# A change to a kernel

A Trainium2 kernel in Tile. Each change is traced through the code before it is run; then its result is given, and at the end why.

## The reference

~~~python
import jax, jax.numpy as jnp
from jax import lax
import numpy as np
D_MODEL = 1024
BATCH = 1
SEQ = 2048
DEPTH = 1
CHUNK = 64
Q_BLOCK = 128
N_HEADS = 8
D_LATENT = D_MODEL // 8
V_HEAD_DIM = 64
ATTN_WIDTH = N_HEADS * V_HEAD_DIM
IDX_HEADS = 8
IDX_DIM = 64
TOPK_MAX = 256
POOL_WINDOWS = (2, 4, 8, 16)
N_POOL_GROUPS = 4
POOL_WIDTH = D_MODEL // 2
POOL_GROUP = POOL_WIDTH // N_POOL_GROUPS
ROPE_THETA = 500000.0
ROPE_FRACTION = 4
D_FF = 11 * D_MODEL // 4
CONV_WIDTH = 3
LN_EPS = 1e-5
ALPHA = (2.0 * DEPTH) ** 0.25
BETA = (8.0 * DEPTH) ** -0.25
PROJ_SIZES = (N_HEADS * D_LATENT,
              D_LATENT,
              IDX_HEADS * IDX_DIM,
              IDX_HEADS,
              IDX_DIM,
              POOL_WIDTH,
              2 * D_MODEL)
PROJ_WIDTH = sum(PROJ_SIZES)
PROJ_SPLITS = tuple(int(v) for v in np.cumsum(PROJ_SIZES)[:-1])
kernel_name = "hybrid_sparse_pool_convffn_deepnorm"
def layer_norm(x, g, b):
    xf = x.astype(jnp.float32)
    mu = jnp.mean(xf, axis=-1, keepdims=True)
    var = jnp.mean(jnp.square(xf - mu), axis=-1, keepdims=True)
    return ((xf - mu) * lax.rsqrt(var + LN_EPS)).astype(x.dtype) * g + b
def rope_cos_sin(positions, dim):
    half = dim // ROPE_FRACTION // 2
    inv_freq = ROPE_THETA ** (-jnp.arange(half, dtype=jnp.float32) / half)
    ang = positions.astype(jnp.float32)[..., None] * inv_freq
    return jnp.cos(ang), jnp.sin(ang)
def apply_partial_rope(x, cos, sin):
    half = cos.shape[-1]
    r = 2 * half
    if x.ndim == 4:
        cos, sin = cos[:, :, None, :], sin[:, :, None, :]
    cos, sin = cos.astype(x.dtype), sin.astype(x.dtype)
    x1, x2 = x[..., :half], x[..., half:r]
    return jnp.concatenate([x1 * cos - x2 * sin, x2 * cos + x1 * sin, x[..., r:]], axis=-1)
def sparse_indexed_attention(q, k_lat, v_lat, q_idx, w_idx, k_idx):
    B, S, H, DL = q.shape
    topk = min(TOPK_MAX, S // 4)
    n_blocks = S // Q_BLOCK
    key_chunk = jnp.arange(S) // CHUNK
    attn_scale = DL ** -0.5
    idx_scale = IDX_DIM ** -0.5
    head_w_scale = IDX_HEADS ** -0.5
    gather = jax.vmap(lambda table, ids: table[ids])
    def one_block(blk):
        start = blk * Q_BLOCK
        qb = lax.dynamic_slice_in_dim(q, start, Q_BLOCK, axis=1)
        qib = lax.dynamic_slice_in_dim(q_idx, start, Q_BLOCK, axis=1)
        wib = lax.dynamic_slice_in_dim(w_idx, start, Q_BLOCK, axis=1)
        q_chunk = (start + jnp.arange(Q_BLOCK)) // CHUNK
        admissible = key_chunk[None, :] <= q_chunk[:, None]
        rel = jax.nn.relu(jnp.einsum('bqhd,bsd->bqhs', qib, k_idx).astype(jnp.float32) * idx_scale)
        idx_score = jnp.einsum('bqh,bqhs->bqs', wib.astype(jnp.float32) * head_w_scale, rel)
        idx_score = jnp.where(admissible[None], idx_score, -jnp.inf)
        _, sel = lax.top_k(idx_score, topk)
        valid = (sel // CHUNK) <= q_chunk[None, :, None]
        k_sel = gather(k_lat, sel)
        v_sel = gather(v_lat, sel)
        s = jnp.einsum('bqhd,bqkd->bqhk', qb, k_sel).astype(jnp.float32) * attn_scale
        s = jnp.where(valid[:, :, None, :], s, -jnp.inf)
        p = jax.nn.softmax(s, axis=-1).astype(v_sel.dtype)
        return jnp.einsum('bqhk,bqkd->bqhd', p, v_sel)
    out = lax.map(one_block, jnp.arange(n_blocks))
    return jnp.transpose(out, (1, 0, 2, 3, 4)).reshape(B, S, H, DL)
def multiscale_pool(u, w_pool, pool_scale):
    B, S, _ = u.shape
    cs = jnp.cumsum(u.astype(jnp.float32), axis=1)
    t = jnp.arange(S)
    means = []
    for g, w in enumerate(POOL_WINDOWS):
        csg = cs[..., g * POOL_GROUP:(g + 1) * POOL_GROUP]
        lagged = jnp.pad(csg, ((0, 0), (w, 0), (0, 0)))[:, :S]
        count = jnp.minimum(t + 1, w).astype(jnp.float32)[None, :, None]
        means.append((csg - lagged) / count)
    pooled = jnp.concatenate(means, axis=-1).astype(u.dtype) - u
    grouped = pooled.reshape(B, S, N_POOL_GROUPS, POOL_GROUP)
    mixed = jnp.einsum('bsgc,gcd->bsgd', grouped, w_pool).reshape(B, S, POOL_WIDTH)
    return mixed * pool_scale
def conv_ffn(x, conv_w, conv_b, w_up, w_down):
    h = x @ w_up
    h = lax.conv_general_dilated(h, conv_w[:, None, :], window_strides=(1,),
                                 padding=[(CONV_WIDTH - 1, 0)],
                                 dimension_numbers=('NWC', 'WIO', 'NWC'),
                                 feature_group_count=2 * D_FF) + conv_b
    gate, val = jnp.split(h, 2, axis=-1)
    return (jax.nn.silu(gate) * val) @ w_down
def setup_inputs(seed: int = 0) -> dict:
    key = jax.random.key(seed)
    ks = jax.random.split(key, 18)
    def nrm(k, shape, scale):
        return jax.random.normal(k, shape, jnp.float32) * scale
    x = nrm(ks[0], (BATCH, SEQ, D_MODEL), 1.0)
    offsets = jax.random.randint(ks[1], (BATCH, 1), 0, 4096, dtype=jnp.int32)
    positions = (offsets + jnp.arange(SEQ, dtype=jnp.int32)[None, :]).astype(jnp.int32)
    return {
        "x": x,
        "positions": positions,
        "w_in": nrm(ks[2], (DEPTH, D_MODEL, PROJ_WIDTH), D_MODEL ** -0.5),
        "w_uv": nrm(ks[3], (DEPTH, N_HEADS, D_LATENT, V_HEAD_DIM), D_LATENT ** -0.5),
        "w_attn_branch": nrm(ks[4], (DEPTH, ATTN_WIDTH, D_MODEL), ATTN_WIDTH ** -0.5),
        "w_pool": nrm(ks[5], (DEPTH, N_POOL_GROUPS, POOL_GROUP, POOL_GROUP), POOL_GROUP ** -0.5),
        "pool_scale": 1.0 + nrm(ks[6], (DEPTH, POOL_WIDTH), 0.1),
        "w_pool_branch": nrm(ks[7], (DEPTH, POOL_WIDTH, D_MODEL), POOL_WIDTH ** -0.5),
        "w_out": nrm(ks[8], (DEPTH, D_MODEL, D_MODEL), BETA * D_MODEL ** -0.5),
        "ln1_g": 1.0 + nrm(ks[9], (DEPTH, D_MODEL), 0.02),
        "ln1_b": nrm(ks[10], (DEPTH, D_MODEL), 0.02),
        "conv_w": nrm(ks[11], (DEPTH, CONV_WIDTH, 2 * D_FF), CONV_WIDTH ** -0.5),
        "conv_b": nrm(ks[12], (DEPTH, 2 * D_FF), 0.01),
        "w_ffn_up": nrm(ks[13], (DEPTH, D_MODEL, 2 * D_FF), D_MODEL ** -0.5),
        "w_ffn_down": nrm(ks[14], (DEPTH, D_FF, D_MODEL), BETA * D_FF ** -0.5),
        "ln2_g": 1.0 + nrm(ks[15], (DEPTH, D_MODEL), 0.02),
        "ln2_b": nrm(ks[16], (DEPTH, D_MODEL), 0.02),
    }
def reference(x, positions, w_in, w_uv, w_attn_branch, w_pool, pool_scale, w_pool_branch,
              w_out, ln1_g, ln1_b, conv_w, conv_b, w_ffn_up, w_ffn_down, ln2_g, ln2_b):
    B, S, _ = x.shape
    cos_q, sin_q = rope_cos_sin(positions, D_LATENT)
    cos_i, sin_i = rope_cos_sin(positions, IDX_DIM)
    for l in range(DEPTH):
        proj = x @ w_in[l]
        q, c_kv, q_idx, w_idx, k_idx, pool_in, gate_logits = jnp.split(proj, PROJ_SPLITS, axis=-1)
        q = apply_partial_rope(q.reshape(B, S, N_HEADS, D_LATENT), cos_q, sin_q)
        k_lat = apply_partial_rope(c_kv, cos_q, sin_q)
        q_idx = apply_partial_rope(q_idx.reshape(B, S, IDX_HEADS, IDX_DIM), cos_i, sin_i)
        k_idx = apply_partial_rope(k_idx, cos_i, sin_i)
        attn = sparse_indexed_attention(q, k_lat, c_kv, q_idx, w_idx, k_idx)
        attn = jnp.einsum('bshd,hde->bshe', attn, w_uv[l]).reshape(B, S, ATTN_WIDTH)
        branch_a = attn @ w_attn_branch[l]
        branch_b = multiscale_pool(pool_in, w_pool[l], pool_scale[l]) @ w_pool_branch[l]
        gate_a, gate_b = jnp.split(jax.nn.sigmoid(gate_logits), 2, axis=-1)
        mixed = (gate_a * branch_a + gate_b * branch_b) @ w_out[l]
        x = layer_norm(ALPHA * x + mixed, ln1_g[l], ln1_b[l])
        ffn = conv_ffn(x, conv_w[l], conv_b[l], w_ffn_up[l], w_ffn_down[l])
        x = layer_norm(ALPHA * x + ffn, ln2_g[l], ln2_b[l])
    return x
_drawn_inputs = setup_inputs
def setup_inputs(seed=0):
    import zlib
    import numpy as np
    out = dict(_drawn_inputs(seed))
    spreads = {}
    factors = {'ln1_g': 2.723, 'ln1_b': 2.801, 'conv_b': 8.0, 'ln2_g': 2.865, 'ln2_b': 2.858}
    for name, (base, spread) in spreads.items():
        noise = np.random.default_rng([zlib.crc32(name.encode()), seed]).standard_normal(out[name].shape)
        drawn = base * np.exp(spread * noise) if base else spread * noise
        out[name] = __import__('jax').numpy.asarray(drawn.astype(out[name].dtype))
    for name, factor in factors.items():
        out[name] = (out[name] * factor).astype(out[name].dtype)
    return out
~~~

## The kernel

This version passes the check below. Parts that the changes do not touch are left out, as marked.

~~~python
import math
from contextlib import ExitStack
import concourse.bass as bass
import concourse.tile as tile
from concourse import mybir
from concourse.masks import make_identity
from concourse._compat import with_exitstack
F32 = mybir.dt.float32
F32R = mybir.dt.float32r
BF16 = mybir.dt.bfloat16
F16 = mybir.dt.float16
I32 = mybir.dt.int32
AF = mybir.ActivationFunctionType
OP = mybir.AluOpType
PSUM = bass.MemoryType.PSUM
S, D = 2048, 1024
P = 128
NB = S // P
G = 512
NG = S // G
RB = G // P
DC = D // P
H, DL, VD = 8, 128, 64
IH, ID = 8, 64
TOPK = 256
PW = 512
WINDOWS = (2, 4, 8, 16)
HALO = 16
DFF = 2816
NF = DFF // P
EPS = 1e-5
ALPHA = 2.0 ** 0.25
C_Q, C_KV, C_IDX, C_POOL, C_GA, C_GB = 0, 1024, 1024, 1736, 2248, 3272
W_IDX = 712
ROT = 16
FREQS = [500000.0 ** (-i / ROT) for i in range(ROT)]
TWO_PI = (6.28125, 0.0019350051879882812, 3.019813448190689e-07, 1.0253376273028358e-11)
MAGIC = 12582912.0
PI32 = 3.1415925
NEG = -3e38
MASKED = -1e30
ULP = 0.6 * 2.0 ** -23
SCALE = DL ** -0.5
SPLIT = (0, 256, 448, 448, 640, 768, 896, 1024)
LAG = 2
LEAD = 2.5
SLACK = 3.0
NPRE = 2
OFF = (4,)
PB = 0
FW = ()
DG = 2
DQ = 0
MS = 'vector'
FIN = 1
GROUPS = ((0, 1), (2,), (3,))
P1AT = (2, 2)
P1N = 1
NFIRST = 1
FINE = "fine"
PAUSE = "pause"
GRAIN = 1
RATE = 0.75
CAP = 1.5
EARLY = 2
SWITCH = "A--"
NSH = (12, 4)
TAIL = ("DPP", "A--", "APV", "D--", "A--", "D--", "A--", "D--")
SCAN = 1.04
def drain(gen):
    for _ in gen:
        pass
class Clocks:
    def __init__(self):
        self.pe = self.dve = self.act = self.pool = 0.0
        self.work = {"dve": 0.0, "act": 0.0, "pool": 0.0}
    def slowest(self):
        return max(self.dve, self.act)
    def backlog(self):
        return self.slowest() - self.pe
class Paced:
    def __init__(self, engine, which, clocks):
        self._e, self._w, self._c = engine, which, clocks
    def __getattr__(self, name):
        f = getattr(self._e, name)
        if not callable(f) or name == "dma_start":
            return f
        def call(*args, **kw):
# ... lines 89 to 112 left out
    def __init__(self, nc, clocks):
        self.tensor = Paced(nc.tensor, "pe", clocks)
        self.vector = Paced(nc.vector, "dve", clocks)
        self.scalar = Paced(nc.scalar, "act", clocks)
        self.gpsimd = Paced(nc.gpsimd, "pool", clocks)
        self.sync = nc.sync
class Share:
    def __init__(self, gen, steps, of):
        self.gen, self.rate, self.credit, self.done = gen, steps / of, 0.0, False
    def tick(self):
        self.credit += self.rate
        while self.credit > 0 and not self.done:
            self.credit -= 1
            self.step()
    def step(self):
        try:
            next(self.gen)
        except StopIteration:
            self.done = True
    def flush(self):
        while not self.done:
            self.step()
class Weights:
    def __init__(self, k, specs, pool=True, first=False):
        self.k, self.specs, self.pool, self.first = k, specs, pool, first
        self.raw, self.parts, self.off = {}, {}, ()
    def load(self, i):
        if i < len(self.specs) and i not in self.raw:
            tiles = []
            for ap in self.specs[i]:
                t = self.k.raw(list(ap.shape))
                self.k.nc.sync.dma_start(t, ap)
                tiles.append(t)
            self.raw[i] = tiles
    def load_one(self, i, n):
        ap = self.specs[i][n]
        t = self.k.raw(list(ap.shape))
        self.k.nc.sync.dma_start(t, ap)
        return t
    def split(self, i, pool=None):
        pool = self.pool and i not in self.off if pool is None else pool
        if i < len(self.specs) and i not in self.parts:
            self.load(i)
            self.parts[i] = [self.k.split_new(t, pool=pool or self.first and (i, n) != (0, 0))
                             for n, t in enumerate(self.raw[i])]
            self.raw[i] = None
    def get(self, i, ahead=2):
        self.split(i)
        for j in range(1, ahead + 1):
            self.load(i + j)
        self.split(i + 1)
        return self.parts.pop(i)
class Kern:
    def __init__(self, ctx, tc, a, out):
# ... lines 167 to 169 left out
        self.const = ctx.enter_context(tc.tile_pool(name="const", bufs=1))
        self.big = ctx.enter_context(tc.tile_pool(name="big", bufs=42))
        self.mid = ctx.enter_context(tc.tile_pool(name="mid", bufs=8))
        self.sm = ctx.enter_context(tc.tile_pool(name="sm", bufs=4))
        self.p1 = ctx.enter_context(tc.tile_pool(name="p1", bufs=4, space=PSUM))
        self.p2 = ctx.enter_context(tc.tile_pool(name="p2", bufs=2, space=PSUM))
        self.dram = ctx.enter_context(tc.tile_pool(name="dram", bufs=1, space=bass.MemoryType.DRAM))
        self.n = 0
        self.credit = self.seen = 0.0
    def _name(self, s):
        self.n += 1
        return f"{s}{self.n}"
    def T(self, shape, dt=F32):
        return self.big.tile(shape, dt, tag="s4", name=self._name("b"))
    def raw(self, shape):
        return self.T(shape)
    def M(self, shape, dt=F32):
        return self.mid.tile(shape, dt, tag="s2", name=self._name("m"))
    def C(self, shape, dt=F32, name="c"):
        n = self._name(name)
        return self.const.tile(shape, dt, tag=n, name=n)
    def sml(self, shape, dt=F32, tag="t", bufs=None):
        return self.sm.tile(shape, dt, tag=tag, name=self._name(tag), bufs=bufs)
    def PS1(self, shape=(P, 512)):
        return self.p1.tile(list(shape), F32, tag="p1", name=self._name("p1_"))
    def PS2(self, shape=(P, 1024)):
        return self.p2.tile(list(shape), F32, tag="p2", name=self._name("p2_"))
    def DT(self, shape, dt=F32, name="d"):
        n = self._name(name)
        return self.dram.tile(shape, dt, tag=n, name=n)
    def split(self, hi, lo, src, pool=False):
        nc = self.nc
        if pool:
            nc.gpsimd.tensor_scalar(hi, src, 1.0, 1.0, op0=OP.mult, op1=OP.mult)
            nc.gpsimd.tensor_tensor(lo, src, hi.bitcast(F32), op=OP.subtract)
        else:
            nc.scalar.activation(hi, src, AF.Copy)
            nc.vector.tensor_tensor(lo, src, hi.bitcast(F32), op=OP.subtract)
    def split_new(self, src, pool=False):
        hi, lo = self.T(list(src.shape), F32R), self.T(list(src.shape), F32R)
        self.split(hi, lo, src, pool)
        return hi, lo
    def mm3(self, ps, ah, al, bh, bl, first, last):
        mm = self.nc.tensor.matmul
        mm(ps, ah, bh, start=first, stop=False)
        mm(ps, ah, bl, start=False, stop=False)
        mm(ps, al, bh, start=False, stop=last)
    def store(self, dst, src):
        self.stores.append((dst, src))
    def after(self, n, f):
        if n == 0:
            f()
        else:
            self.late.append([n, f])
    def flush(self):
        while self.late:
            self.late.pop(0)[1]()
# ... lines 227 to 249 left out
    def run_to_end(self, gen):
        for step in gen:
            self.turn(step)
    def settle(self):
        for _ in range(2):
            for dst, src in self.older:
                self.nc.sync.dma_start(dst, src)
            self.older, self.stores = self.stores, []
    def tables(self):
        nc = self.nc
        posf = self.M([NB, P])
        nc.vector.tensor_copy(posf, self.posi)
        inv = self.C([P, ROT], name="inv")
        for i, f in enumerate(FREQS):
            nc.gpsimd.memset(inv[:, i:i + 1], f)
        pp = self.PS1()
        nc.tensor.transpose(pp[:, :NB], posf, self.ident[:NB, :NB])
        pos = self.C([P, NB], name="pos")
        nc.vector.tensor_copy(pos, pp[:, :NB])
        self.cos = self.C([P, NB, ROT], name="cos")
        self.sin = self.C([P, NB, ROT], name="sin")
        n = NB * ROT
        ang = self.M([P, NB, ROT])
        nc.vector.tensor_tensor(ang, pos.unsqueeze(2).to_broadcast([P, NB, ROT]),
                                inv[:, None, :].to_broadcast([P, NB, ROT]), op=OP.mult)
        ang = ang.rearrange("p b r -> p (b r)")
        kf = self.M([P, n])
        for s in (2.0 ** 21, 2.0 ** 10, 1.0):
            nc.vector.tensor_scalar(kf, ang, 1.0 / (2 * math.pi * s), MAGIC, op0=OP.mult, op1=OP.add)
            nc.vector.tensor_scalar(kf, kf, MAGIC, None, op0=OP.subtract)
            for c in TWO_PI:
                nc.vector.scalar_tensor_tensor(ang, kf, -c * s, ang, op0=OP.mult, op1=OP.add)
        for tab, shift in ((self.sin, 0.0), (self.cos, math.pi / 2)):
            r = self.M([P, n])
            nc.vector.tensor_scalar(r, ang, shift, None, op0=OP.add)
            nc.vector.tensor_scalar(kf, r, PI32, -2 * math.pi, op0=OP.is_gt, op1=OP.mult)
            nc.vector.tensor_tensor(r, r, kf, op=OP.add)
            nc.vector.tensor_scalar(r, r, PI32, -PI32, op0=OP.min, op1=OP.max)
            nc.scalar.activation(tab.rearrange("p b r -> p (b r)"), r, AF.Sin)
        sc = self.M([4, P])
        nc.sync.dma_start(sc, self.a["pool_scale"].rearrange("o (g p) -> (o g) p", p=P))
        nc.tensor.transpose(pp[:, 16:20], sc, self.ident[:4, :4])
        nc.vector.tensor_copy(self.pscale, pp[:, 16:20])
        wp = self.T([P, 4, P])
        nc.sync.dma_start(wp, self.a["w_pool"][0].rearrange("g c d -> c g d"))
        self.wpool = self.C([P, 2, 4, P], F32R, name="wpool")
        self.split(self.wpool[:, 0], self.wpool[:, 1], wp)
    def setup(self):
        nc = self.nc
        self.ident = self.C([P, P], name="ident")
        make_identity(self.tc.nc, self.ident)
        self.mhalf = self.C([P, 1], name="mhalf")
        nc.gpsimd.memset(self.mhalf, -0.5)
        self.ws = self.C([P, NB, IH], name="ws")
        self.kst = self.C([P, S], F32R, name="kst")
        self.halo = self.C([P, 4, HALO], name="halo")
        nc.gpsimd.memset(self.halo, 0.0)
        self.rcount = self.C([P, HALO], name="rcount")
        for t in range(HALO):
            nc.gpsimd.memset(self.rcount[:, t:t + 1], 1.0 / (t + 1))
        self.pscale = self.C([P, 4], name="pscale")
        self.d_cv = [self.DT([G, DL], name="cv") for _ in range(NG)]
        self.d_xT = [[self.DT([P, 2, 2, G], name="xT") for _ in range(DC // 2)] for _ in range(NG)]
        self.d_qi = [self.DT([P, IH * ID], name="qi") for _ in range(NB)]
        self.d_kT = [self.DT([P, G], name="kT") for _ in range(NG)]
        self.d_q = [self.DT([P, H, G], name="q") for _ in range(NG)]
        self.d_gm = [self.DT([P, DC, 2, G], name="gm") for _ in range(NG)]
        self.d_msk = [self.DT([P, P * (b + 1)], BF16, name="msk") for b in range(NB)]
        self.d_at = [self.DT([P, 4, G], name="at") for _ in range(NG)]
        self.d_x1 = [self.DT([P, D], name="x1") for _ in range(NB)]
        self.I = {}
        w = self.a["w_in"][0]
        def cols(c0, n):
            v = w[:, c0:c0 + n].rearrange("(k p) c -> p k c", p=P)
            return [v[:, 0:4], v[:, 4:8]]
        wpb = self.a["w_pool_branch"][0].rearrange("(k p) c -> p k c", p=P)
        specs = []
        self.wi = Weights(self, [cols(C_IDX, 256), cols(C_IDX + 256, 256), cols(C_IDX + 512, 200)], pool=False,
                          first=True)
        for g in range(NG):
            specs += [cols(C_POOL + 256 * c, 256) for c in range(2)]
            specs += [cols(C_Q + 256 * c, 256) for c in range(4)]
            specs += [cols(C_GA + 256 * j, 256) for j in range(4)]
            for j in range(4):
                specs += [cols(C_GB + 256 * j, 256), [wpb[:, :, 256 * j:256 * j + 256]]]
        self.ab = Weights(self, specs)
        self.nab = len(specs) // NG
    def load_x(self, g, parts=1):
        self.xr[g] = [self.T([P, D]) for _ in range(RB)]
        self.load_x_part(g, 0, D // parts)
    def load_x_part(self, g, c0, c1):
        for rb, t in enumerate(self.xr[g]):
            self.nc.sync.dma_start(t[:, c0:c1], self.a["x"][0, (g * RB + rb) * P:(g * RB + rb + 1) * P, c0:c1])
    def transpose_rows(self, rows, out, banks=2):
        for c in range(DC // 2):
            if banks == 1:
                hi, lo = self.T([P, 2, G], F32R), self.T([P, 2, G], F32R)
                for i in range(2):
                    ps = self.PS1()
                    for rb in range(RB):
                        d0 = (2 * c + i) * P
                        self.nc.tensor.transpose(ps[:, rb * P:(rb + 1) * P], rows[rb][:, d0:d0 + P], self.ident)
                    self.split(hi[:, i], lo[:, i], ps)
                out.append((hi, lo))
# ... lines 354 to 356 left out
            for i in range(2):
                for rb in range(RB):
                    d0 = (2 * c + i) * P
                    self.nc.tensor.transpose(ps[:, i, rb * P:(rb + 1) * P], rows[rb][:, d0:d0 + P], self.ident)
            out.append(self.split_new(ps))
            yield 0.9
    def pre_transpose(self, g, pairs):
        out = []
        gen = self.transpose_rows(self.xr.pop(g), out)
        for _ in range(pairs):
            next(gen)
        self.early = (out, gen, pairs)
    def transpose_ahead(self, g, use):
        if self.early is None:
            self.pre_transpose(g, 1)
        (self.xt, gen, n), self.early = self.early, None
        for c in range(DC // 2):
            if c + 1 >= n:
                next(gen, None)
            use(c)
            for i, t in enumerate(self.xt[c]):
                self.store(self.d_xT[g][c][:, i], t.bitcast(F32))
            yield
    def load_parts(self, g, pairs):
        for c in pairs:
            parts = self.T([P, 2, G], F32R), self.T([P, 2, G], F32R)
            for i, t in enumerate(parts):
                self.nc.sync.dma_start(t.bitcast(F32), self.d_xT[g][c][:, i])
            self.xr.setdefault(g, []).append(parts)
    def proj_t(self, ps, w, c0, pairs=range(DC // 2)):
        for dc in (2 * c + i for c in pairs for i in range(2)):
            xh, xl = self.xt[dc // 2]
            wh, wl = w[dc // 4]
            i, j = dc % 2, dc % 4
            self.mm3(ps, wh[:, j, c0:c0 + P], wl[:, j, c0:c0 + P], xh[:, i], xl[:, i], dc == 0, dc == DC - 1)
            if i and dc + 1 < DC and (dc // 2) % GRAIN == GRAIN - 1:
                yield FINE
    def proj_r(self, ps, w, rb, n, pairs=range(DC // 2)):
        r = slice(rb * P, (rb + 1) * P)
        for dc in (2 * c + i for c in pairs for i in range(2)):
            xh, xl = self.xt[dc // 2]
            wh, wl = w[dc // 4]
            i, j = dc % 2, dc % 4
            self.mm3(ps, xh[:, i, r], xl[:, i, r], wh[:, j, :n], wl[:, j, :n], dc == 0, dc == DC - 1)
            if i and dc + 1 < DC and (dc // 2) % GRAIN == GRAIN - 1:
                yield FINE
# ... lines 403 to 421 left out
    def proj_index(self, g, done):
        nc = self.nc
        rows = [self.T([P, 704]) for _ in range(RB)]
        self.rows[g] = rows
        for c in range(3):
            if g == 0:
                self.wi_parts.append(self.wi.get(c))
            w = self.wi_parts[c]
            n = 256 if c < 2 else 200
            if c == 0:
                accs = [self.PS1() for _ in range(RB)]
                def use(pair):
                    for rb in range(RB):
                        drain(self.proj_r(accs[rb][:, :256], w, rb, 256, [pair]))
                yield from self.transpose_ahead(g, use)
                if g + 1 < NG:
                    self.load_x(g + 1)
                else:
                    self.ab.split(0)
                    self.load_parts(0, range(NFIRST))
            for rb in range(RB):
                if c == 0:
                    ps = accs[rb]
                else:
                    if (c, rb) == P1AT and g + 1 < NG:
                        self.pre_transpose(g + 1, P1N)
                    ps = self.PS1()
                    yield from self.proj_r(ps[:, :n], w, rb, n)
                b = g * RB + rb
                if c < 2:
                    nc.scalar.activation(rows[rb][:, c * 256:(c + 1) * 256], ps[:, :256], AF.Copy)
                else:
                    nc.scalar.activation(rows[rb][:, 512:640], ps[:, :128], AF.Copy)
                    nc.scalar.activation(rows[rb][:, 640:704], ps[:, 136:200], AF.Copy)
                    nc.scalar.activation(self.ws[:, b], ps[:, 128:136], AF.Copy, scale=IH ** -0.5)
                yield 2.6
            if c == 0 and g == 0:
                self.tables()
            if c == 1 and done:
                done()
    def finish_index(self, g):
        nc = self.nc
        rows = self.rows.pop(g)
        krs, kds = self.M([P, RB, DL]), self.M([P, RB, 2, ID])
        for rb in range(RB):
            b = g * RB + rb
            r = rows[rb]
            self.store(self.d_cv[g][rb * P:(rb + 1) * P, :], r[:, :DL])
            kr = krs[:, rb]
            self.rope((kr[:, 0:16], kr[:, 16:32]), (r[:, 0:16], r[:, 16:32]),
                      self.cos[:, b], self.sin[:, b], [P, ROT])
            nc.scalar.activation(kr[:, 32:], r[:, 32:DL], AF.Copy)
            v = r[:, 128:704].rearrange("p (h d) -> p h d", d=ID)
            cb = self.cos[:, b, ::2][:, None, :].to_broadcast([P, 9, 8])
            sb = self.sin[:, b, ::2][:, None, :].to_broadcast([P, 9, 8])
            self.rope((v[:, :, 0:8], v[:, :, 8:16]), (v[:, :, 0:8], v[:, :, 8:16]), cb, sb, [P, 9, 8])
            self.store(self.d_qi[b], r[:, 128:640])
            kd = kds[:, rb]
            nc.vector.tensor_copy(kd, r[:, 640:704][:, None, :].to_broadcast([P, 2, ID]))
        def transposes():
            self.keys(g, krs, kds)
        return transposes
    def keys(self, g, krs, kds):
# ... lines 485 to 487 left out
        for rb in range(RB):
            nc.tensor.transpose(pk[:, rb * P:(rb + 1) * P], krs[:, rb], self.ident)
            nc.tensor.transpose(pi[:, rb * P:(rb + 1) * P], kds[:, rb].rearrange("p a d -> p (a d)"), self.ident)
        kT = self.M([P, G])
        nc.scalar.activation(kT, pk, AF.Copy)
# ... lines 493 to 522 left out
    def store_q(self):
        g, c, rows = self.qpend.pop(0)
        for i in range(2):
            ps = self.PS1()
            for rb in range(RB):
                self.nc.tensor.transpose(ps[:, rb * P:(rb + 1) * P], rows[:, rb, i * DL:(i + 1) * DL], self.ident)
            t = self.M([P, G])
            self.nc.scalar.activation(t, ps, AF.Copy)
            self.nc.scalar.dma_start(self.d_q[g][:, 2 * c + i], t)
# ... lines 532 to 560 left out
        def first():
            nc.gpsimd.tensor_copy(self.halo[:, k], u[:, G:])
            add()
        def add():
            cur, s = st["cur"], st["s"]
            nxt = self.T([P, HALO + G])
            lo = HALO - (win - 2 * s)
            nc.gpsimd.tensor_tensor(nxt[:, lo:], cur[:, lo:], cur[:, lo - s:HALO + G - s], op=OP.add)
            st["cur"], st["s"] = nxt, 2 * s
        def last():
            add() if k else first()
            self.fins.append([FIN, less])
        def less():
            cur = st["cur"]
            p = self.M([P, G])
            nc.vector.scalar_tensor_tensor(p, cur[:, HALO:], 1.0 / win, u[:, HALO:], op0=OP.mult, op1=OP.subtract)
            if g == 0:
                t = self.sml([P, HALO], tag="head")
                nc.gpsimd.tensor_tensor(t[:, :win], cur[:, HALO:HALO + win], self.rcount[:, :win], op=OP.mult)
                nc.gpsimd.tensor_tensor(p[:, :win], t[:, :win], u[:, HALO:HALO + win], op=OP.subtract)
            t = self.T([P, 2, G], F32R)
            self.split(t[:, 0], t[:, 1], p)
            self.pooled.append(t)
        return [first] * (k > 0) + [add] * (k - 1) + [last]
    def lazy_step(self):
        for f in self.fins:
            f[0] -= 1
        if self.fins and self.fins[0][0] <= 0:
            self.fins.pop(0)[1]()
        if self.lazy:
            self.lazy.pop(0)()
# ... lines 592 to 604 left out
    def proj_gates(self, g):
# ... lines 606 to 618 left out
                def gate(dst=self.d_gm[g][:, 2 * j + i, 0], ps=ps):
                    ga = self.M([P, G])
                    nc.scalar.activation(ga, ps, AF.Sigmoid)
                    nc.scalar.dma_start(dst, ga)
                self.after(DG, gate)
                yield 5.2
        for j in range(4):
# ... lines 626 to 636 left out
            for i in range(2):
                ps = self.PS1()
                yield from self.proj_t(ps, w, i * P)
                def gate(ps=ps):
                    gb = self.M([P, G])
                    nc.scalar.activation(gb, ps, AF.Sigmoid)
                    gates.append(gb)
                self.after(DG, gate)
                yield 5.2
            if j == 3 and g + 1 < NG:
                self.load_parts(g + 1, range(NPRE, DC // 2))
            if j == 3 and g + 1 == NG:
                self.scores_to(1)
            (wh, wl), = self.ab.get(base + 5 + 2 * j)
            for i in range(2):
# ... lines 652 to 659 left out
                nc.vector.tensor_tensor(gates[i], ps, gates[i], op=OP.mult)
                self.store(self.d_gm[g][:, 2 * j + i, 1], gates[i])
                if j == 3 and g + 1 == NG:
                    self.scores_to(2 * i + 2)
                yield 2.6
    def index_scores(self, g):
# ... lines 666 to 668 left out
        def load(b):
            rows[b] = self.M([P, IH * ID])
            nc.sync.dma_start(rows[b], self.d_qi[b])
        def double(b):
            qd = doubled[b] = self.T([P, IH, 2, ID])
            nc.vector.tensor_copy(qd, rows.pop(b).rearrange("p (h d) -> p h d", d=ID)[:, :, None, :]
                                  .to_broadcast([P, IH, 2, ID]))
        def prepare(b):
            qd = doubled.pop(b)
            ps = self.PS2([P, IH, P])
            for h in range(IH):
                nc.tensor.transpose(ps[:, h], qd[:, h].rearrange("p a d -> p (a d)"), self.ident)
            parts[b] = self.split_new(ps)
        load(blocks[0])
        yield PAUSE
        double(blocks[0])
        yield PAUSE
        prepare(blocks[0])
        yield PAUSE
        for b in blocks:
            N = P * (b + 1)
            more = b + 1 in blocks
            if more:
                load(b + 1)
            qh, ql = parts.pop(b)
            if N <= 1024:
                spans = [(0, N)]
            else:
                spans = [(0, N - SPLIT[b // 2]), (N - SPLIT[b // 2], N)]
            tiles = [self.T([P, hi - lo]) for lo, hi in spans]
            self.I[b] = tiles
            for h in range(IH):
                if h == 3 and more:
                    double(b + 1)
                if h == 5 and more:
                    prepare(b + 1)
                wsc = self.ws[:, b, h:h + 1]
                for t, (lo, hi) in enumerate(spans):
                    nch = 1 if hi - lo <= 512 else 2
                    cw = (hi - lo) // nch
                    ps = self.PS2([P, 2, 512])
                    for c in range(nch):
                        ks = slice(lo + c * cw, lo + c * cw + cw)
                        nc.tensor.matmul(ps[:, c, :cw], qh[:, h], self.kst[:, ks], start=True, stop=False)
                        nc.tensor.matmul(ps[:, c, :cw], ql[:, h], self.kst[:, ks], start=False, stop=True)
                    rl = self.T([P, nch, cw])
                    nc.scalar.activation(rl, ps[:, :nch, :cw], AF.Relu, scale=ID ** -0.5)
# ... lines 716 to 723 left out
    def select(self, halves):
# ... lines 725 to 731 left out
        F = []
# ... lines 733 to 777 left out
        for _ in pend:
            pass
        for k, half in enumerate(halves):
# ... lines 781 to 801 left out
            for i, b in enumerate(half):
                N = P * (b + 1)
# ... lines 804 to 837 left out
    def attn_setup(self):
        v0, k0, v1, k1, w = self.vkw
        (a, b), (c, d) = self.split_new(k0), self.split_new(v0)
        self.uvh, self.uvl = self.split_new(w, pool=True)
        (e, f), (g, h) = self.split_new(k1, pool=True), self.split_new(v1, pool=True)
        self.kh, self.kl, self.vh, self.vl = [a, e], [b, f], [c, g], [d, h]
# ... lines 844 to 859 left out
    def split_q(self, b):
        q, m = self.qraw.pop(b)
        self.qs[b] = self.split_new(q, pool=b > 0) + (m,)
    def scores(self, b, hf):
# ... lines 864 to 874 left out
        N = P * (b + 1)
# ... lines 876 to 909 left out
    def values(self, b, hf):
        nc = self.nc
        st = self.unit.pop((b, hf))
        acc = []
        def av(kb, pt):
# ... lines 915 to 918 left out
            if kb == b:
                i = b % 2
                if i == 0:
                    self.pair[hf] = (self.T([P, 4, 2, P], F32R), self.T([P, 4, 2, P], F32R), [])
                oh, ol, rs = self.pair[hf]
                rs.append(st["r"])
                o = self.T([P, 4, P])
                nc.scalar.activation(o.rearrange("p h q -> p (h q)"), acc[0], AF.Copy)
                self.split(oh[:, :, i], ol[:, :, i], o, pool=PB <= b < NB - 1)
                if i == 1:
                    r = self.M([P, 2, 4, VD])
                    for n, v in enumerate(rs):
                        nc.gpsimd.tensor_copy(r[:, n], v.unsqueeze(2).to_broadcast([P, 4, VD]))
                    self.tails.append([2, lambda: tail(oh, ol, r)])
        def tail(oh, ol, r):
            u, v = self.PS1([P, 2, 2, P]), self.PS1([P, 2, 2, P])
            for j in range(2):
                for i in range(2):
                    nc.tensor.transpose(v[:, j, i], r[:, i, 2 * j:2 * j + 2].rearrange("p h e -> p (h e)"), self.ident)
            rs = self.M([P, 2, 2, P])
            nc.scalar.activation(rs, v, AF.Copy)
            for j in range(2):
                for i in range(2):
                    h4 = 2 * j + i
                    h = hf * 4 + h4
                    self.mm3(u[:, j], self.uvh[:, h], self.uvl[:, h], oh[:, h4], ol[:, h4], i == 0, i == 1)
            at = self.M([P, 2, 2, P])
            nc.vector.tensor_tensor(at, u, rs, op=OP.mult)
            g, rb = divmod(b - 1, RB)
            self.store(self.d_at[g][:, 2 * hf:2 * hf + 2, rb * P:(rb + 2) * P], at.rearrange("p j i q -> p j (i q)"))
        for kb in range(b + 1):
            ps = self.PS1([P, 4, P])
            for h4 in range(4):
                p = st["p"][h4][kb // 8]
                nc.tensor.transpose(ps[:, h4], p[:, (kb % 8) * P:(kb % 8 + 1) * P], self.ident)
            pt = self.T([P, 2, 512], F32R)
            self.split(pt[:, 0], pt[:, 1], ps.rearrange("p h q -> p (h q)"))
            self.avq.append(lambda kb=kb, pt=pt: av(kb, pt))
            self.advance(LAG)
            yield 1.1
    def advance(self, lag):
        for t in self.tails:
            t[0] -= 1
        while self.tails and self.tails[0][0] <= 0:
            self.tails.pop(0)[1]()
        while len(self.avq) > lag:
            self.avq.pop(0)()
    def attention_start(self):
        units = [(b, hf) for b in range(NB) for hf in range(2)]
        self.units = units
        self.ends = [0]
        for b, _ in units:
            self.ends.append(self.ends[-1] + b + 1)
        self.spos, self.sdone = 0.0, False
        def chain():
            for b, hf in units:
                for part in self.scores(b, hf):
                    yield part * (b + 1)
        self.schain = chain()
    def ahead(self, tpos):
        t = tpos + LEAD
        u = 0
        while u < len(self.units) and self.ends[u + 1] <= t:
            u += 1
        if u + 1 >= len(self.units):
            target = self.ends[-1] + 1
        else:
            part = (t - self.ends[u]) / (self.ends[u + 1] - self.ends[u])
            target = self.ends[u + 1] + part * (self.ends[u + 2] - self.ends[u + 1])
        self.scores_to(target)
    def scores_to(self, target):
        while not self.sdone and self.spos < target - 1e-6:
            step = next(self.schain, None)
            if step is None:
                self.sdone = True
            else:
                self.spos += step
    def attention(self):
        tpos = 0
        for u, (b, hf) in enumerate(self.units):
            self.ahead(tpos)
            self.scores_to(self.ends[u + 1])
            if u + 1 == len(self.units):
                self.wab = [self.mix_load("w_attn_branch", k, True) for k in range(4)]
            for _ in self.values(b, hf):
                tpos += 1
                self.ahead(tpos)
                yield
        for _ in range(3):
            self.advance(0)
    def load_norm(self, g, b):
        t = []
        for n in (g, b):
            v = self.T([P, D])
            self.nc.sync.dma_start(v, self.a[n].partition_broadcast(P).rearrange("p o d -> p (o d)"))
            t.append(v)
        return t
    def moments(self, y):
        nc = self.nc
        st = self.sml([P, 2, nc.vector.BN_STATS_DIM], tag="bn")
        for i in range(2):
            nc.vector.bn_stats(st[:, i], y[:, i * 512:(i + 1) * 512])
        mv = self.sml([P, nc.vector.BN_AGGR_DIM], tag="mv")
        nc.vector.bn_aggr(mv, st)
        return mv
    def layer_norm(self, y, gb):
        nc = self.nc
        mv = self.moments(y)
        v, r, t = (self.sml([P, 1], tag=x) for x in ("lv", "lr", "lt"))
        nc.gpsimd.tensor_scalar(v, mv[:, 1:2], EPS, None, op0=OP.add)
        self.rsqrt(r, t, v)
        nc.vector.scalar_tensor_tensor(y, y, mv[:, 0:1], gb[0], op0=OP.subtract, op1=OP.mult)
        nc.vector.scalar_tensor_tensor(y, y, r, gb[1], op0=OP.mult, op1=OP.add)
    def rsqrt(self, r, t, v):
        nc = self.nc
        nc.gpsimd.tensor_tensor(r, v, self.mhalf, op=OP.pow)
        nc.gpsimd.tensor_tensor(t, r, r, op=OP.mult)
        nc.gpsimd.tensor_tensor(t, t, v, op=OP.mult)
        nc.gpsimd.tensor_scalar(t, t, -0.5, 1.5, op0=OP.mult, op1=OP.add)
        nc.gpsimd.tensor_tensor(r, r, t, op=OP.mult)
    def mix_load(self, w, k, pool):
        t = self.T([P, D])
        self.nc.sync.dma_start(t, self.a[w][0, k * P:(k + 1) * P, :])
        return self.split_new(t, pool=pool)
    def mix_out(self):
        nc = self.nc
        def load_at(g):
            t = [self.T([P, 2, G]) for _ in range(2)]
            for i in range(2):
                nc.sync.dma_start(t[i], self.d_at[g][:, 2 * i:2 * i + 2])
            return t
        gms = []
        def load_gm(n):
            if n < NG * DC:
                gm = self.T([P, 2, G])
                nc.sync.dma_start(gm, self.d_gm[n // DC][:, n % DC])
                gms.append(gm)
# ... lines 1056 to 1135 left out
    def x1_rows(self, hf, q, rbs=range(RB)):
        t = []
        for rb in rbs:
            r = self.T([P, D])
            self.nc.sync.dma_start(r, self.d_x1[hf * 8 + q * RB + rb])
            t.append(r)
        return t
# ... lines 1143 to 1176 left out
    def ffn(self):
# ... lines 1178 to 1197 left out
        def hidden(ab, hh, hlow, lo=0, hi=1024, engine=nc.gpsimd):
            c = slice(lo, hi)
            engine.tensor_tensor(ab[0][:, c], ab[0][:, c], ab[1][:, c], op=OP.mult)
            nc.scalar.activation(hh[:, c], ab[0][:, c], AF.Copy)
            engine.tensor_tensor(hlow[:, c], ab[0][:, c], hh[:, c].bitcast(F32), op=OP.subtract)
        def project(ps, w, q):
            wh, wl = w
            for dc in range(DC):
                xh, xl = xts[q][dc // 2]
                self.mm3(ps[:, q], wh[:, dc], wl[:, dc], xh[:, dc % 2], xl[:, dc % 2], dc == 0, dc == DC - 1)
# ... lines 1208 to 1224 left out
        def norm_tick():
            for gen in list(norming):
                if next(gen, "end") == "end":
                    norming.remove(gen)
        def norm(acc, hf, gb, rb):
            where = {"P": nc.gpsimd, "V": nc.vector, "-": None}
            act, gain, shift = (where.get(x, x == "A") for x in (TAIL[rb] if hf else SWITCH))
            b = hf * 8 + rb
            norming.append(self.norm_stages(acc[rb], gb, act, gain, shift, self.out[0, b * P:(b + 1) * P, :]))
            norm_tick()
        def load_acc(acc, hf):
            t = self.T([P, D])
            nc.sync.dma_start(t, self.d_x1[hf * 8 + len(acc)])
            acc.append(t)
        def norms(acc):
            gb = self.load_norm("ln2_g", "ln2_b")
            for rb in range(8):
                norm(acc, 0, gb, rb)
                yield
            while norming:
                norm_tick()
                yield
        old, acc = None, []
        for hf in range(2):
            pend = []
            for f in range(NF):
# ... lines 1251 to 1302 left out
                if f == NF - 1 and hf == 0:
                    ahead = []
                    def transposed():
                        for r in (rows, None):
                            ahead.append([])
                            yield from self.transpose_rows(r or self.x1_rows(1, 1), ahead[-1])
                    tr = Share(transposed(), 8, 8)
                    tr.step()
                    tr.step()
                    for n, _ in enumerate(down(pend, acc)):
                        if n < 3 or n > 4:
                            tr.step()
                        yield
# ... lines 1316 to 1318 left out
                elif f == NF - 1:
                    gb = self.load_norm("ln2_g", "ln2_b")
                    for _ in down(pend, acc, done=lambda rb: norm(acc, 1, gb, rb)):
                        yield
                    while norming:
                        norm_tick()
                elif f and (hf == 0 or f > 2) and (hf == 0 or f < NF - 2):
                    drain(down(pend[:-1], acc, hf == 0 and f == 1))
                    pend = pend[-1:]
                yield
    def scores_and_selection(self, groups):
        for g in groups:
            yield from self.index_scores(g)
        blocks = [b for g in groups for b in range(g * RB, (g + 1) * RB) if b >= 2]
        h = len(blocks) // 2 if len(blocks) < 4 else 2
        yield from self.select([blocks[:h], blocks[h:]])
    def run(self):
        self.qpend, self.rows, self.wi_parts, self.keyed, self.selected = [], {}, [], -1, 1
        self.early, self.xr = None, {}
        self.qraw, self.qs, self.unit, self.avq, self.tails = {}, {}, {}, [], []
        self.pair = {}
        self.load_x(0, 2)
        self.posi = self.M([NB, P], I32)
        self.nc.sync.dma_start(self.posi, self.a["positions"].rearrange("o (b p) -> (o b) p", p=P))
        self.setup()
        self.wi.raw[0] = [self.wi.load_one(0, 0)]
        self.load_x_part(0, D // 2, D)
        self.wi.raw[0].append(self.wi.load_one(0, 1))
        self.pre_transpose(0, 2)
        self.wi.split(0)
        for groups in GROUPS:
            self.bg.append((lambda g=groups[-1]: self.keyed >= g, self.scores_and_selection(groups)))
        done = None
        for g in range(NG):
            self.run_to_end(self.proj_index(g, done))
            done = self.finish_index(g)
        self.load_parts(0, range(NFIRST, DC // 2))
        for g in range(NG):
            for i, step in enumerate(self.proj_pool(g)):
                if i == 1 and g == 0:
                    done()
                    self.wi_parts = None
                self.turn(step)
            self.run_to_end(self.proj_q(g))
            self.run_to_end(self.proj_gates(g))
# ... lines 1364 to 1370 left out
def hybrid_block(ctx, tc, a, out):
    Kern(ctx, tc, a, out).run()
_INS = ["x", "positions", "w_in", "w_uv", "w_attn_branch", "w_pool", "pool_scale", "w_pool_branch", "w_out",
        "ln1_g", "ln1_b", "conv_w", "conv_b", "w_ffn_up", "w_ffn_down", "ln2_g", "ln2_b"]
def kernel(**inputs):
    import numpy as np
    import concourse.bacc as bacc
    from concourse.bass_utils import run_bass_kernel_spmd
    nc = bacc.Bacc("TRN2", target_bir_lowering=False, num_devices=1)
    arrays, a = {}, {}
    for name in _INS:
        v = np.ascontiguousarray(inputs[name])
        arrays[f"in_{name}_dram"] = v
        a[name] = nc.dram_tensor(f"in_{name}_dram", v.shape, mybir.dt.from_np(v.dtype), kind="ExternalInput").ap()
    out = nc.dram_tensor("out_0_dram", (1, S, D), F32, kind="ExternalOutput").ap()
# ... lines 1386 to 1390 left out
~~~

## The check

Each version is built for the chip and then run in the instruction-level simulator with its race detector on. The run must end, and the outputs must be finite and agree with the reference within bounds. A version can fail by a data race, a semaphore race, a deadlock, NaN or inf, wrong values, a read of memory that it has not written, or a refusal by the build. The simulator fills memory that was never written with NaN and refuses most reads of bytes that still belong to an earlier tile. Tile gives a tile its slot at its first write; tiles of one tag take their slots in the order in which the code first writes them, while other ready work may be reordered; a deadlock over slots is found when the kernel is built. The race detector takes semaphore waits and drains, with what follows from them, as order. Queue order serves between TensorE's matmuls and transposes, except in the row-tile case below; on another engine it does not order a compute instruction's write after an earlier compute instruction's read, whatever the distance. It also counts as data races, when nothing orders them, two engines on one PSUM bank and 32-partition quadrant, reads included; two matmuls from different row tiles of one tiling mode into one bank and quadrant; and two Pool instructions in which different Q7 cores both read or both write the same 16 partitions, the cores being counted from each operand's start partition. A wait on an engine's compute instruction covers its earlier compute instructions. Most reads of SBUF or PSUM bytes last written under another tensor's name are refused, padding included.

## Change 1, to the kernel above

~~~diff
--- before.py
+++ after.py
@@ -42,10 +42,16 @@
 ULP = 0.6 * 2.0 ** -23
 SCALE = DL ** -0.5
 SPLIT = (0, 256, 448, 448, 640, 768, 896, 1024)
-LAG = 2
+LAG = 3
 LEAD = 2.5
 SLACK = 3.0
 NPRE = 2
+PN = (1, 1, 1)
+PG = (0,)
+HD, HP = 3, 5
+XAT = 0
+SPC, SPN, SPG = 0, 1, 0
+TLAG = 3
 OFF = (4,)
 PB = 0
 FW = ()
@@ -65,7 +71,7 @@
 EARLY = 2
 SWITCH = "A--"
 NSH = (12, 4)
-TAIL = ("DPP", "A--", "APV", "D--", "A--", "D--", "A--", "D--")
+TAIL = ("DPP", "A--", "APV", "D--", "A--", "A--", "A--", "A--")
 SCAN = 1.04
 def drain(gen):
     for _ in gen:
@@ -286,9 +292,7 @@
             nc.vector.tensor_tensor(r, r, kf, op=OP.add)
             nc.vector.tensor_scalar(r, r, PI32, -PI32, op0=OP.min, op1=OP.max)
             nc.scalar.activation(tab.rearrange("p b r -> p (b r)"), r, AF.Sin)
-        sc = self.M([4, P])
-        nc.sync.dma_start(sc, self.a["pool_scale"].rearrange("o (g p) -> (o g) p", p=P))
-        nc.tensor.transpose(pp[:, 16:20], sc, self.ident[:4, :4])
+        nc.tensor.transpose(pp[:, 16:20], self.psc, self.ident[:4, :4])
         nc.vector.tensor_copy(self.pscale, pp[:, 16:20])
         wp = self.T([P, 4, P])
         nc.sync.dma_start(wp, self.a["w_pool"][0].rearrange("g c d -> c g d"))
@@ -375,7 +379,7 @@
                 next(gen, None)
             use(c)
             for i, t in enumerate(self.xt[c]):
-                self.store(self.d_xT[g][c][:, i], t.bitcast(F32))
+                self.spill.append((self.d_xT[g][c][:, i], t.bitcast(F32)))
             yield
     def load_parts(self, g, pairs):
         for c in pairs:
@@ -433,10 +437,13 @@
                 def use(pair):
                     for rb in range(RB):
                         drain(self.proj_r(accs[rb][:, :256], w, rb, 256, [pair]))
-                yield from self.transpose_ahead(g, use)
-                if g + 1 < NG:
-                    self.load_x(g + 1)
-                else:
+                n = 0
+                for _ in self.transpose_ahead(g, use):
+                    if n == (XAT if g else 3) and g + 1 < NG:
+                        self.load_x(g + 1)
+                    n += 1
+                    yield
+                if g + 1 == NG:
                     self.ab.split(0)
                     self.load_parts(0, range(NFIRST))
             for rb in range(RB):
@@ -454,6 +461,10 @@
                     nc.scalar.activation(rows[rb][:, 512:640], ps[:, :128], AF.Copy)
                     nc.scalar.activation(rows[rb][:, 640:704], ps[:, 136:200], AF.Copy)
                     nc.scalar.activation(self.ws[:, b], ps[:, 128:136], AF.Copy, scale=IH ** -0.5)
+                if c >= SPC and (g or c >= SPG):
+                    for _ in range(SPN):
+                        if self.spill:
+                            self.store(*self.spill.pop(0))
                 yield 2.6
             if c == 0 and g == 0:
                 self.tables()
@@ -680,11 +691,14 @@
                 nc.tensor.transpose(ps[:, h], qd[:, h].rearrange("p a d -> p (a d)"), self.ident)
             parts[b] = self.split_new(ps)
         load(blocks[0])
-        yield PAUSE
+        for _ in range(PN[0] if g in PG else 1):
+            yield PAUSE
         double(blocks[0])
-        yield PAUSE
+        for _ in range(PN[1] if g in PG else 1):
+            yield PAUSE
         prepare(blocks[0])
-        yield PAUSE
+        for _ in range(PN[2] if g in PG else 1):
+            yield PAUSE
         for b in blocks:
             N = P * (b + 1)
             more = b + 1 in blocks
@@ -698,9 +712,9 @@
             tiles = [self.T([P, hi - lo]) for lo, hi in spans]
             self.I[b] = tiles
             for h in range(IH):
-                if h == 3 and more:
+                if h == HD and more:
                     double(b + 1)
-                if h == 5 and more:
+                if h == HP and more:
                     prepare(b + 1)
                 wsc = self.ws[:, b, h:h + 1]
                 for t, (lo, hi) in enumerate(spans):
@@ -929,7 +943,7 @@
                     r = self.M([P, 2, 4, VD])
                     for n, v in enumerate(rs):
                         nc.gpsimd.tensor_copy(r[:, n], v.unsqueeze(2).to_broadcast([P, 4, VD]))
-                    self.tails.append([2, lambda: tail(oh, ol, r)])
+                    self.tails.append([TLAG, lambda: tail(oh, ol, r)])
         def tail(oh, ol, r):
             u, v = self.PS1([P, 2, 2, P]), self.PS1([P, 2, 2, P])
             for j in range(2):
@@ -1004,7 +1018,7 @@
                 tpos += 1
                 self.ahead(tpos)
                 yield
-        for _ in range(3):
+        while self.avq or self.tails:
             self.advance(0)
     def load_norm(self, g, b):
         t = []
@@ -1336,10 +1350,12 @@
         self.qpend, self.rows, self.wi_parts, self.keyed, self.selected = [], {}, [], -1, 1
         self.early, self.xr = None, {}
         self.qraw, self.qs, self.unit, self.avq, self.tails = {}, {}, {}, [], []
-        self.pair = {}
+        self.pair, self.spill = {}, []
         self.load_x(0, 2)
         self.posi = self.M([NB, P], I32)
         self.nc.sync.dma_start(self.posi, self.a["positions"].rearrange("o (b p) -> (o b) p", p=P))
+        self.psc = self.M([4, P])
+        self.nc.sync.dma_start(self.psc, self.a["pool_scale"].rearrange("o (g p) -> (o g) p", p=P))
         self.setup()
         self.wi.raw[0] = [self.wi.load_one(0, 0)]
         self.load_x_part(0, D // 2, D)
@@ -1351,6 +1367,8 @@
         done = None
         for g in range(NG):
             self.run_to_end(self.proj_index(g, done))
+            while self.spill:
+                self.store(*self.spill.pop(0))
             done = self.finish_index(g)
         self.load_parts(0, range(NFIRST, DC // 2))
         for g in range(NG):
~~~

### Trace

**Step 1, the diff in order.**
- Constants: `LAG` 2 to 3, new `PN, PG, HD, HP, XAT, SPC, SPN, SPG, TLAG`. Big-pool tag `s4` is touched through `pt`.
- `TAIL`: entries 5 and 7 go from "D--" to "A--".
- `tables`: `sc` and its DMA go; `self.psc` is transposed into `pp[:, 16:20]`.
- `transpose_ahead`: the `d_xT` stores go to `self.spill`.
- `proj_index`: `load_x(g + 1)` moves into the transpose loop, reusing the name `n`; one spill is released per `(c, rb)`.
- `index_scores`: PAUSE counts and head numbers become names.
- `values`: tail delay 2 to 3 (`TLAG`).
- `attention`: `for _ in range(3)` becomes `while self.avq or self.tails`.
- `run`: `self.spill`, `self.psc` (tag `s2`) and its load; a spill flush after each `proj_index`.

**Step 2, the renamed constants.** `HD, HP = 3, 5` are the old numbers. `PN` is all ones, so each loop yields once for g in `PG` and once otherwise. Nothing changes there.

**Step 3, TAIL.** In `norm`, `where.get(x, x == "A")` gives True for "A" and False for "D"; "-" gives None. Entries 1 and 4 already pass the triple (True, None, None) with `hf` = 1. The inside of `norm_stages` is left out, but the new triples take a branch the same function already takes with the same shapes, on a different `acc[rb]`. All eight entries are still there.

**Step 4, psc.** Who writes it before the read? `run` creates it and issues the DMA before `setup()`, and `tables` runs later, inside `proj_index(0)` after c = 0. The view `"o (g p) -> (o g) p"` fills [4, 128], exactly what the transpose reads. Identity `[:4, :4]` and output [128, 4] are unchanged. Slots of tag `s2`: `posi`, `psc`, `posf`, `ang`, `kf`, `r`, `r` make 7 if nothing were freed, against bufs=8. `posi` is freed by `posf`'s copy anyway. No printed line between takes an `M` tile and keeps it. `pp` is read into `pos` and later into `pscale`, as the dependencies on one tile require. This closes.

**Step 5, the reuse of `n`.** `n = 256 if c < 2 else 200` is set, then for c = 0 `n = 0` and the loop ends with n = 4. Does a c = 0 line use n as a width afterwards? `ps = accs[rb]` bypasses `ps[:, :n]`; the copy takes `ps[:, :256]`; `use` names 256 literally. At c = 1 n is set anew to 256, at c = 2 to 200. The clobber is harmless.

**Step 6, when x is loaded.** `transpose_ahead` yields 4 times. For g = 0 the load occurs at n = 3, after the last pair. For g = 1 and 2 it occurs at n = 0: pair 0 came from `pre_transpose`, pair 1 was just made, and pairs 2 and 3 are still to come. `self.xr.pop(g)` happened earlier, and the new list sits under key g + 1, so no rows are confused. `pre_transpose(g + 1)` at (2, 2) finds its key. For g = 3 no x is loaded, and `ab.split(0)` and `load_parts(0, range(1))` follow as before.

**Step 7, slots for the early load.** Could the four new x tiles take slots that pairs 2 and 3 need? Tag `s4` has 42. At g = 1: split index weights 3 x 2 x 2 = 12, x(1) 4, x(2) 4, xt 8, previous rows 4 while their stores wait, new rows 4: 36. At g = 2 the count is the same. Is background scoring adding score tiles? Group entry (0, 1) waits for `self.keyed >= 1`, and the transposes for group 1 are the `done` run at c = 1 of `proj_index(2)`. Hence no background score tiles exist during c = 0 of g = 1 or 2. From c = 1 on, x(g+1) was live before the change as well. No cycle shows.

**Step 8, the spills.** Each group makes 4 pairs x 2 = 8 entries. With `SPC` = 0, `SPG` = 0 and `SPN` = 1, steps (0,0) to (0,3) release 4 and (1,0) to (1,3) the other 4; c = 2 finds the list empty, and the flush in `run` is a safeguard. Are xt tiles held longer? All 8 are read by `proj_r` to (2,3), so their lifetime was already that long, provided that `turn` issues stores steadily (its body is left out).

Is each `d_xT` store traced before its load? The earliest load is `load_parts(0, range(1))` at g = 3; its store was released at (0,0) of g = 0, three groups earlier. The `load_parts(0, range(1, 4))` entries were released in g = 0 too. `d_xT[3]` is released by (1,3) of g = 3 and is loaded only in later gate phases. The Trainium skill's DMA page says a DMA reading what another wrote needs the completion semaphore; Tile generates that from the traced order, which is right here.

**Step 9, LAG = 3.** Step s of `values` appends and then pops while more than 3 remain, so av of step s runs at s + 3. The queue is FIFO, so crossing from unit (0,0) with one entry to (0,1) to (1,0) keeps accumulations in order, each with its own `acc`. Where `acc` is allocated is left out; a FIFO pop means no interleaving of two units. `pt` tiles: at most 4 live instead of 3, one more slot of `s4`. `p` tiles are released by the transposes in `values`, not by av, so they are unaffected.

What about `st["r"]`, kept from an even block to the odd one? Ends are 0, 1, 2, 4, 6, 9, 12. Unit 2's last av moves from step 6 to step 7. At step 6, t = 7.5 gives target 10.5, in unit 5; at step 7, t = 8.5 gives 11.5, also in unit 5. Five `r` tiles are live at most in both. At step 9, target 14 reaches unit 6, with units 0 and 2 gone: four. No growth there.

**Step 10, TLAG = 3.** A tail pushed in one `advance` runs in the third later one. Unit (1,0) ends at step 4, so av at 7 and tail at 10; (1,1): av at 9, tail at 12; (2,0): av at 12 with a new pair. Tails run before avq pops, so (1,1)'s tail is traced before (2,0)'s allocation. For large b the extra delay is one step in about sixteen. The closures take `oh, ol, r` from that call's variables, and `tail` from its own `values` frame, whose `hf` and `b` do not change. PSUM tag `p1`: `acc`, `u`, `v` make 3 of 4 at a tail.

**Step 11, the end.** Unit 31's last av is popped in the first `advance(0)` after the loop, and its tail carries 3. Three calls would leave it unrun; the `while` makes a fourth. Each call decrements every tail, so the loop ends, and the last `d_at` store is queued.

**Step 12, slots in attention.** Split keys and values hold 8, `uvh` and `uvl` 2, two large units' `p` up to 16, pairs 4, `o` 1, `pt` 4: 35. Query parts, masks and temporaries come from `load_q`, `split_q` and `scores`, mostly left out, so the total cannot be formed. One more `pt` is the open risk.

**Step 13, forecast.** Every traced read has its writer before it, the shadowed `n` is not read, and the longer lag is drained by the new loop. The riskiest new access is the last `d_at` store, closed by `while self.avq or self.tails`. What remains is a slot deadlock in attention, possible but not shown. A pass is expected.

Verdict before the run: it passes the check (chance of passing: 81 in 100).

### Result

The version passed the check.

## Why change 1 passed

A near version produced NaN or inf:

~~~text
NonfiniteError: at81_183 has 65536 nan elements, 50%
~~~

From that version to this one:

~~~diff
--- before.py
+++ after.py
@@ -1019,5 +1019,5 @@
                 self.ahead(tpos)
                 yield
-        for _ in range(3):
+        while self.avq or self.tails:
             self.advance(0)
     def load_norm(self, g, b):
~~~

The riskiest place is the end of `attention`. `advance` first decrements every entry of `self.tails` and runs at most those that reach zero, and only then pops `self.avq`. The last `av` of unit (15, 1) is popped in the first closing `advance(0)`, which appends its tail with `TLAG` = 3. The next three calls take it to 2, 1 and 0, so it runs in the fourth call. With the old count of 2, `for _ in range(3)` was exactly enough. With 3 it is one call short.

The near version differs only in that loop. There the last `tail` is never traced, so its `self.store(self.d_at[g][:, 2 * hf:2 * hf + 2, rb * P:(rb + 2) * P], ...)` is missing. With g = 3, rb = 2 and hf = 1 that leaves 128 x 2 x 256 = 65536 elements unwritten. `load_at` reads `[:, 2:4]`, which is 128 x 2 x 512 = 131072 elements, half of them missing. That matches "65536 nan elements, 50%". The message names `at81_183`, likely the `d_at` tensor of group 3. That unwritten memory reads as NaN is the check's rule.

`while self.avq or self.tails` ties the number of calls to the queues, not to either lag. Each call decrements the counters, so it also ends.

The trace in hindsight. The forecast was right. Step 11 decided it: it counts the fourth call and says "Three calls would leave it unrun", which the near version's run confirms. One detail of step 8 is false: pair 0 has two stores, and with one release per step the first leaves the spill list at (0,0) and the second at (0,1), not both at (0,0); both still come long before the load at g = 3, so its conclusion holds. Step 12 could not form the slot total, and step 10's "`acc`, `u`, `v` make 3 of 4" rests on the left-out allocation of `acc`; it also leaves out the `ps` that `values` has just handed to `split`. The pass settles that no slot deadlock arises in attention, and that the early `load_x(g + 1)` of step 7 fits. Steps 3 and 8 leaned on the left-out bodies of `norm_stages` and `turn`; the pass settles both for this check. A run on a chip: not run.

To carry over. When the delay of a countdown queue is raised, count the flush calls at the end, including whether an entry appended during a flush call is decremented only from the next one.
